# Two-layer network with delta-rule, dilated attention, retention, Hyena and feed-forward mixing

A Trainium2 kernel in Tile, and a series of changes to it. Each change is traced through the code, then its result is given.

The kernel keeps 512 tokens of 1024 features in the tile `x` and adds the output of each mixer to it through `out_unit`. In the projections TensorE works on operands that `split` and `fetch` divide into a high and a low part, and `mm3` sums three products of these parts in PSUM. In `deltanet` four steps `st` visit chunk `st` forwards and chunk `3 - st` backwards; `gated_norm` then normalizes and gates each `O[c]`, and `gated_turn` transposes it for `out_proj4`. `retention` normalizes, gates and transposes its four tiles `Os[t]` with the same two functions. Tiles of one tag share `bufs` slots, semaphores are derived from the tiles that each traced instruction reads and writes, and `issue_after` adds an ordering edge on one engine.

## The inputs

The reference program's inputs, by name, type and shape:

~~~text
x: float32 [1, 512, 1024]
norm_mix: float32 [2, 1024]
norm_ffn: float32 [2, 1024]
final_norm: float32 [1024]
ab_w_in: float32 [1, 1024, 3600]
dn_conv_w: float32 [1, 3, 1536]
dn_a_log: float32 [1, 2, 4]
dn_dt_bias: float32 [1, 2, 4]
dn_norm_w: float32 [1, 128]
ab_w_out: float32 [1, 1024, 1024]
cd_w_in: float32 [1, 1024, 3072]
ret_log_decay: float32 [1, 2, 4]
hy_conv_w: float32 [1, 3, 1536]
hy_conv_b: float32 [1, 1536]
hy_w1: float32 [1, 33, 64]
hy_b1: float32 [1, 64]
hy_f1: float32 [1, 64]
hy_w2: float32 [1, 64, 64]
hy_b2: float32 [1, 64]
hy_f2: float32 [1, 64]
hy_w3: float32 [1, 64, 1024]
hy_bias: float32 [1, 512]
cd_w_out: float32 [1, 1024, 1024]
ffn_w_in: float32 [2, 1024, 5632]
ffn_conv_w: float32 [2, 3, 2816]
ffn_conv_b: float32 [2, 2816]
ffn_w_out: float32 [2, 2816, 1024]
~~~

## The kernel

This version passes the check below. Parts that the changes do not touch are left out, as marked.

~~~python
import math
from contextlib import ExitStack
import numpy as np
import concourse.bass as bass
import concourse.tile as tile
from concourse import mybir
F32 = mybir.dt.float32
F32R = mybir.dt.float32r
AF = mybir.ActivationFunctionType
ALU = mybir.AluOpType
AX = mybir.AxisListType
PSUM = bass.MemoryType.PSUM
S = 512
D = 1024
DFF = 2816
NT = 4
KT = 8
EPS = 1e-6
NEG = -1e30
def host_constants():
    f32 = np.float32
    c = {}
# ... lines 23 to 56 left out
def bc(ap, shape):
    return ap.to_broadcast(shape)
class Norm:
    out = None
    def __init__(self, k, src):
        self.k, self.src = k, src
        self.ss, self.xn, self.h, self.turned = {}, {}, None, []
    def load(self):
        self.w = self.k.cst.tile([128, D], F32, tag="nrow", name="nrow")
        self.k.nc.sync.dma_start(self.w, bc(self.src, [128, D]))
    def spread(self):
        k, nc = self.k, self.k.nc
        row = k.xp.tile([1, D], F32, tag="xn", name="nrow1")
        nc.scalar.dma_start(row, self.src)
        one = k.sm.tile([1, 128], F32, tag="jk2", name="one1", bufs=1)
        nc.vector.memset(one, 1.0)
        self.w = k.cst.tile([128, D], F32, tag="nrow", name="nrow")
# ... lines 74 to 77 left out
    def square(self, t, c0=0):
        k, nc = self.k, self.k.nc
        if c0 == 0:
            self.ss[t] = k.sm.tile([128, 4], F32, tag="ss", name="ss", bufs=8)
        ss = self.ss[t]
        jk = k.sm.tile([128, 512], F32, tag="jk", name="jk", bufs=1)
# ... lines 84 to 90 left out
    def first_half(self, t):
        x = self.k.x[:, t, :512]
        self.k.nc.gpsimd.tensor_tensor(x, x, self.w[:, :512], op=ALU.mult)
    def finish(self, t):
        k, nc, r = self.k, self.k.nc, self.ss[t][:, 2:3]
        xs = [k.x[:, t, :512], k.x[:, t, 512:]]
        nc.scalar.mul(xs[0], xs[0], r)
        nc.vector.scalar_tensor_tensor(xs[1], xs[1], r, self.w[:, 512:], op0=ALU.mult, op1=ALU.mult)
        for h in range(2):
            nc.sync.dma_start(self.out[t * 128:t * 128 + 128, h * 512:h * 512 + 512], xs[h])
    def whole(self, t):
        k = self.k
        ss = self.ss[t] = k.sm.tile([128, 4], F32, tag="ss", name="ss", bufs=8)
        xn = self.xn[t] = k.xp.tile([128, D], F32, tag="xn", name="xn")
        k.nc.scalar.activation(xn, k.x[:, t, :], AF.Square, scale=1.0 / 32, accum_out=ss[:, 0:1])
        k.nc.gpsimd.tensor_scalar(ss[:, 1:2], ss[:, 0:1], EPS, 0.0, op0=ALU.add, op1=ALU.add)
        k.nc.gpsimd.tensor_tensor(ss[:, 2:3], ss[:, 1:2], k.mhalf[:, 0:1], op=ALU.pow)
    def scale(self, t):
        k = self.k
        if t not in self.xn:
            self.xn[t] = k.xp.tile([128, D], F32, tag="xn", name="xn")
        xn = self.xn[t]
        for h in range(2):
            sl = slice(h * 512, h * 512 + 512)
            k.nc.vector.scalar_tensor_tensor(xn[:, sl], k.x[:, t, sl], self.ss[t][:, 2:3], self.w[:, sl], op0=ALU.mult, op1=ALU.mult)
    def turn(self, t, gs=(0, 1)):
        k = self.k
        if self.h is None:
            self.h = [[k.big.tile([128, 4, S], F32R, tag="h", name=f"h{n}{g}") for g in range(2)] for n in "hl"]
        xn = self.xn[t]
        if t not in self.turned:
            self.turned.append(t)
        for g in gs:
            pt = k.wk((128, 4, 128), "nt")
            for j in range(4):
                kk = 4 * g + j
                k.nc.tensor.transpose(pt[:, j, :], xn[:, kk * 128:kk * 128 + 128], k.ident)
            sl = slice(t * 128, t * 128 + 128)
            k.split(self.h[0][g][:, :, sl], self.h[1][g][:, :, sl], pt)
    def ht(self, k, sl=slice(0, S)):
        return [v[k // 4][:, k % 4, sl] for v in self.h]
    def ht4(self, k, tiles):
        return [v[k // 4][:, k % 4, :].rearrange("p (t c) -> p t c", c=128)[:, tiles, :] for v in self.h]
class K:
    def __init__(self, ctx, tc, I):
        self.tc, self.nc, self.I = tc, tc.nc, I
        nc = self.nc
        pool = lambda n, b, **kw: ctx.enter_context(tc.tile_pool(name=n, bufs=b, **kw))
# ... lines 139 to 145 left out
        self.ident = self.cst.tile([128, 128], F32, name="ident")
        self.mhalf = self.cst.tile([128, 4], F32, name="mhalf")
        nc.scalar.dma_start(self.ident, I["ident"])
        nc.vector.memset(self.mhalf, -0.5)
        self.queue, self.raws, self.ready, self.pool_lo = [], [], [], False
    def new_x(self, nm="x"):
        return self.cst.tile([128, NT, D], F32, tag="x", name=nm)
    def warm_up(self, n):
        p = self.wk((128, 128), "warm")
        for _ in range(n):
            self.nc.tensor.transpose(p, self.ident, self.ident)
    def start(self, n):
# ... lines 158 to 162 left out
        n.whole(0)
        n.scale(0)
        n.whole(1)
        n.scale(1)
        self.fetch()
        for g in range(2):
            for t in range(2):
                n.turn(t, (g,))
        for t in range(2, 4):
            self.fetch()
            n.whole(t)
            n.scale(t)
        self.pool_lo = True
    def load_x(self, t):
        for h in range(2):
            sl = slice(h * 512, h * 512 + 512)
            self.nc.sync.dma_start(self.x[:, t, sl], self.I["x"][0, t * 128:(t + 1) * 128, sl])
    def acc(self, shape=(128, 512), nm="acc"):
        return self.ps.tile(list(shape), F32, tag="acc", name=nm)
    def wk(self, shape=(128, 512), nm="wk"):
        return self.ps.tile(list(shape), F32, tag="wk", name=nm)
    def split(self, hi, lo, src):
        self.nc.scalar.copy(hi, src)
        self.nc.vector.tensor_sub(lo, src, hi)
    def want_cols(self, w, c0, n=128):
        self.queue.append((w[:, c0:c0 + n].rearrange("(k p) c -> p k c", p=128), [128, KT, n], None))
    def want_rows(self, w, r0, nk, c0=0, scale=None):
        self.queue.append((w[r0:r0 + nk * 128, c0:c0 + 512].rearrange("(k p) c -> p k c", p=128), [128, nk, 512], scale))
    def load_w(self):
        src, shape, scale = self.queue.pop(0)
        raw = self.wp.tile(shape, F32, tag="raw", name="raw", bufs=3)
        self.nc.sync.dma_start(raw, src)
        self.raws.append((raw, shape, scale))
    def fetch(self):
        if not self.raws:
            self.load_w()
        raw, shape, scale = self.raws.pop(0)
        hi = self.wp.tile(shape, F32R, tag="whi", name="whi", bufs=WB)
        lo = self.wp.tile(shape, F32R, tag="wlo", name="wlo", bufs=WB)
        if scale is not None:
            sc = scale()
            self.nc.scalar.activation(hi, raw, AF.Copy, scale=sc)
            self.nc.vector.scalar_tensor_tensor(lo, raw, sc, hi, op0=ALU.mult, op1=ALU.subtract)
        else:
            self.nc.scalar.copy(hi, raw)
            (self.nc.gpsimd if self.pool_lo else self.nc.vector).tensor_tensor(lo, raw, hi, op=ALU.subtract)
        self.ready.append((hi, lo))
    def get(self, ahead=2):
        while self.queue and len(self.ready) < ahead:
            self.fetch()
        return self.ready.pop(0)
    def mm3(self, out, a, b, start, stop):
        mm = self.nc.tensor.matmul
        mm(out, a[0], b[0], start=start, stop=False)
        mm(out, a[0], b[1], start=False, stop=False)
        return mm(out, a[1], b[0], start=False, stop=stop)
    def proj_t(self, w, n, out, sl=slice(0, S), within={}):
        for k in range(KT):
            within.get(k, lambda: None)()
            ins = self.mm3(out, (w[0][:, k, :], w[1][:, k, :]), n.ht(k, sl), k == 0, k == KT - 1)
        return ins
    def first(self, n, order, cols=3, at=(1, 1)):
        ws, accs = [], []
        for i in range(cols):
            ws.append(self.get())
            accs.append(self.acc((128, NT, 128), nm=f"first{i}"))
        left = [t for t in order if t not in n.turned]
        at = list(at)
        for half in range(2):
            a, b = sorted(order[2 * half:2 * half + 2])
            sl = slice(a, b + 1, b - a)
            for i in range(cols):
                for k in range(KT):
                    self.mm3(accs[i][:, sl, :], (ws[i][0][:, k, :], ws[i][1][:, k, :]), n.ht4(k, sl), k == 0, k == KT - 1)
                while half == 0 and left and at[-len(left)] == i:
                    n.turn(left.pop(0))
        return [a.rearrange("p t c -> p (t c)") for a in accs]
    def proj_tok(self, n, out_fn, filler=None):
# ... lines 241 to 249 left out
    def out_unit(self, ws, y, t, half, nxt=None, acc=None, k0=0, start=True):
# ... lines 251 to 255 left out
        xs = self.x[:, t, half * 512:half * 512 + 512]
        self.nc.vector.tensor_add(xs, acc, xs)
        if nxt:
            nxt.square(t, half * 512)
            if half:
                (nxt.scale if nxt.out is None else nxt.finish)(t)
    def out_proj4(self, y, nxt=None, order=(0, 1, 2, 3), before={}):
        if nxt:
            nxt.load()
        ws = [self.get() for _ in range(4)]
        for i, t in enumerate(order):
            before.get(i, lambda: None)()
            for half in range(2):
                self.out_unit(ws[2 * half:2 * half + 2], y, t, half, nxt)
            if nxt and i and nxt.out is None:
                nxt.turn(order[i - 1])
        return order
    def out_proj(self, y, nk, nxt=None):
# ... lines 274 to 288 left out
        return 0, 1, 2, 3
    def want_out(self, w, r0, nk, scale=None):
        for half in range(2):
            for j in range(0, nk, 2):
                self.want_rows(w, r0 + j * 128, 2, half * 512, scale)
    def conv3(self, out, ps, w, o, b=None):
        nc = self.nc
        w0, w1, w2 = [w[:, k:k + 1] for k in o]
        if b is None:
            nc.scalar.activation(out, ps, AF.Copy, scale=w1)
        else:
            nc.scalar.activation(out, ps, AF.Identity, scale=w1, bias=b)
        nc.vector.scalar_tensor_tensor(out[:, 1:], ps[:, :S - 1], w0, out[:, 1:], op0=ALU.mult, op1=ALU.add)
        return nc.vector.scalar_tensor_tensor(out[:, :S - 1], ps[:, 1:], w2, out[:, :S - 1], op0=ALU.mult, op1=ALU.add)
    def rows_t(self, pool, srcs, nm):
        nc = self.nc
        rows = sum(s.shape[0] for s in srcs)
        tmp = self.sm.tile([rows, 128], F32, tag="rowt", name="rowt", bufs=1)
# ... lines 307 to 312 left out
        o = pool.tile([128, rows], F32, name=nm)
        nc.vector.tensor_copy(o, pt)
        return o
    def rstd(self, ss, scale, eps, out):
        nc = self.nc
        t = self.sm.tile(list(ss.shape), F32, tag="rst", name="rst")
        nc.gpsimd.tensor_scalar(t, ss, scale, eps, op0=ALU.mult, op1=ALU.add)
        nc.gpsimd.tensor_tensor(out, t, self.mhalf[:, :ss.shape[1]], op=ALU.pow)
    def y_tiles(self):
        return [[self.yp.tile([128, 2, S], F32R, tag="y", name=f"y{n}{a}") for a in range(2)] for n in "hl"]
    @staticmethod
    def y_list(yh, yl):
        return [[v[p // 2][:, p % 2, :] for p in range(4)] for v in (yh, yl)]
    @staticmethod
    def by_tile(y):
        return lambda k, t: [v[k][:, t * 128:t * 128 + 128] for v in y]
    def want_ffn(self, l):
        win, wout = self.I["ffn_w_in"][l], self.I["ffn_w_out"][l]
        for g0, g1 in ((0, 12), (12, 22)):
            for f in range(g0, g1):
                self.want_cols(win, f * 128)
                self.want_cols(win, DFF + f * 128)
            self.want_out(wout, g0 * 128, g1 - g0)
    def ffn(self, l, norm, order, nxt):
        nc = self.nc
        NF = DFF // 128
        with ExitStack() as ctx:
            fp = ctx.enter_context(self.tc.tile_pool(name=f"ffn{l}", bufs=1))
            cw = self.ffn_cw[l]
            for g0, g1 in ((0, 12), (12, 22)):
                gh, gl = [], []
                for f in range(g0, g1):
# ... lines 345 to 350 left out
                    c = fp.tile([128, S], F32, tag="c", name="c", bufs=2)
                    self.conv3(c, gp, cw, (f, NF + f, 2 * NF + f), cw[:, 3 * NF + f:3 * NF + f + 1])
                    sl = fp.tile([128, S], F32, tag="sl", name="sl", bufs=2)
                    nc.scalar.activation(sl, c, AF.Silu)
                    nc.vector.tensor_mul(sl, up, sl)
                    hi = fp.tile([128, S], F32R, tag="ghi", name="ghi", bufs=12)
                    lo = fp.tile([128, S], F32R, tag="glo", name="glo", bufs=12)
# ... lines 358 to 362 left out
    def load_ffn_consts(self):
        I = self.I
        self.ffn_cw = [self.rows_t(self.cst, [I["ffn_conv_w"][l].rearrange("k (f p) -> (k f) p", p=128),
                                              I["ffn_conv_b"][l].rearrange("(f p) -> f p", p=128)], f"ffncw{l}") for l in range(2)]
    def load_rope(self, pool):
        rope = pool.tile([128, 2, S], F32, name="rope")
        self.nc.sync.dma_start(rope, self.I["rope"])
        return rope
    def rope_in(self, pool, ps, scale=1.0, room=None):
        nc = self.nc
        if room is None:
            t = pool.tile([128, S], F32, tag="rt", name="rt", bufs=2)
            sw = pool.tile([128, S], F32, tag="rs", name="rs", bufs=1)
# ... lines 376 to 381 left out
    def rope_out(self, pool, rope, t, sw, moving, tag, bufs):
# ... lines 383 to 386 left out
        o = pool.tile([128, 4 if moving else 2, S], F32R, tag=tag, name=tag, bufs=bufs)
# ... lines 388 to 396 left out
    def rope_room(self):
        return self.xp.tile([128, 2, S], F32, tag="xn", name="room")
    def mm_stack(self, out, a, b, e, cols):
        self.nc.tensor.matmul(out, a[:, e, cols], b[:, e], start=True, stop=False)
        self.nc.tensor.matmul(out, a[:, e, cols], b[:, 2 + e], start=False, stop=True)
# ... lines 402 to 412 left out
    def dilated(self, n, tail):
        nc, I = self.nc, self.I
        V = nc.vector
        with ExitStack() as ctx:
            dp = ctx.enter_context(self.tc.tile_pool(name="dil", bufs=1))
            rope = dp.tile([128, 2, S], F32, name="rope")
            lnc = dp.tile([128, 896], F32, name="lnc")
            v = dp.tile([128, NT, 512], F32, name="dv")
            qk, sm, pT, op = {}, {}, {}, {}
            yh, yl = self.y_tiles()
            def project(p, what, ps=None):
                if ps is None:
                    ps = self.acc(nm="dqk")
                    self.proj_t(self.get(), n, ps)
                qk[p, what] = self.rope_out(dp, rope, *self.rope_in(dp, ps)[:2], what == "k", "d" + what, 3)
            def scores(p, i):
                st = self.sm.tile([128, 6], F32, tag="st", name="st", bufs=8)
                o = 384 - 128 * i
                for e in range(2):
                    sp = self.wk(nm="sp")
                    self.mm_stack(sp, qk[p, "q"], qk[p, "k"], e, slice(i * 128, i * 128 + 128))
                    s_ = dp.tile([128, S], F32, tag="smx", name="smx", bufs=6)
# ... lines 435 to 440 left out
            def turn(p, i):
                for e in range(2):
                    tp = TPD(self)((128, 4, 128), "tp")
                    for j in range(4):
                        nc.tensor.transpose(tp[:, j, :], sm[p, i, e][:, j * 128:j * 128 + 128], self.ident)
                    t = dp.tile([128, 4, 128], F32, tag="pT", name="pT", bufs=4)
                    (V.tensor_copy if e else nc.scalar.copy)(t, tp)
                    pT[p, i, e] = t
            def pv(p, i):
                if i == 0:
                    op[p] = self.acc(nm="op")
                for j in range(4):
                    for e in range(2):
                        h = 2 * p + e
                        nc.tensor.matmul(op[p][64 * e:64 * e + 64, i * 128:i * 128 + 128], v[:, j, h * 64:h * 64 + 64], pT[p, i, e][:, j, :], start=(j == 0), stop=(j == 3))
                if i == 3:
                    self.split(yh[p // 2][:, p % 2, :], yl[p // 2][:, p % 2, :], op[p])
# ... lines 458 to 487 left out
    def want_delta(self):
        w = self.I["ab_w_in"][0]
        self.want_cols(w, 2048, 16)
        for which in (1, 0, 2):
            for h in range(4):
                self.want_cols(w, which * 512 + h * 128)
        for k in range(4):
            self.want_rows(w, k * 256, 2, 1536)
    def s2(self, nm):
        n = len(self.scr)
        self.scri = (self.scri + 1) % n
        return self.scr[self.scri]
    def s2h(self, nm):
        return self.s2(nm).rearrange("p (a b) -> p a b", a=4)
    def gates(self, dp, n):
        nc, I = self.nc, self.I
        V = nc.vector
        self.tri = dp.tile([128, 4, 128], F32, name="tri")
        nc.sync.dma_start(self.tri, I["tri"])
        self.ones = dp.tile([128, 128], F32, name="ones")
        V.memset(self.ones, 1.0)
        w, ws = self.get(), self.sm.tile([128, KT, 32], F32R, tag="jk", name="wba", bufs=1)
# ... lines 510 to 516 left out
        bs = self.sm.tile([128, S], F32, tag="jk", name="bas", bufs=1)[:32]
# ... lines 518 to 521 left out
        T = lambda nm, sh=(128, 4, 8): dp.tile(list(sh), F32, name=nm)
# ... lines 523 to 582 left out
    def gate_operands(self, dp):
        nc = self.nc
        sel = dp.tile([128, 12], F32, name="gsel")
# ... lines 586 to 589 left out
        gx = self.xp.tile([128, 6, 128], F32R, tag="xn", name="gx")
# ... lines 591 to 599 left out
        self.gst = self.wp.tile([128, 8, 128], F32R, tag="raw", name="gst", bufs=3)
        nc.vector.tensor_tensor(self.gst, bc(st[:, None, :], [128, 8, 128]), bc(sel[:, 4:12, None], [128, 8, 128]), op=ALU.mult)
    def delta_prep(self, dp, n, gates, K_, Q_, V_, Z_):
        nc, I = self.nc, self.I
        V = nc.vector
        cw = self.rows_t(dp, [I["dn_conv_w"][0].rearrange("k (f p) -> (k f) p", p=128)], "dncw")
        pend = []
        def turn():
            sl, which, h = pend.pop(0)
            tp = self.wk((128, 4, 128), "tp")
            for cc in range(4):
                nc.tensor.transpose(tp[:, cc, :], sl[:, cc * 128:(cc + 1) * 128], self.ident)
            if which == 2:
                nc.scalar.copy(V_[:, :, h, :], tp)
                return
            ss = self.sm.tile([128, 4], F32, tag="dss", name="dss", bufs=2)
            jk = self.sm.tile([128, 4, 128], F32, tag="jk", name="sq", bufs=1)
            nc.scalar.activation(jk, tp, AF.Square)
            V.tensor_reduce(ss, jk, axis=AX.X, op=ALU.add)
            r = self.sm.tile([128, 4, 1], F32, tag="dr", name="dr", bufs=2)
            self.rstd(ss, 1.0, 1e-6, r[:, :, 0])
            if which == 0:
                nc.gpsimd.tensor_scalar(r, r, 128 ** -0.5, None, op0=ALU.mult)
            V.tensor_tensor((Q_, K_)[which][:, :, h, :], tp, bc(r, [128, 4, 128]), op=ALU.mult)
        def tile(which, h):
            f = which * 4 + h
            ap = self.acc(nm="ap")
            self.last_ap = self.proj_t(self.get(), n, ap).ins
            next(gates, None)
            c = self.vscr.pop(0) if which == 2 else self.s2("c")
            self.last_conv = self.conv3(c, ap, cw, (f, 12 + f, 24 + f)).ins
            if which < 2 or h == 0:
                nc.scalar.activation(c, c, AF.Silu)
            pend.append((c, which, h))
# ... lines 634 to 657 left out
    def deltanet(self, n, gates, yb, nxt):
        nc, I = self.nc, self.I
        V = nc.vector
        with ExitStack() as ctx:
            dp = ctx.enter_context(self.tc.tile_pool(name="dn", bufs=1))
            scr = self.new_x("scr").rearrange("p a (b c) -> p (a b) c", b=2)
            self.scr, self.scri = [scr[:, i] for i in range(6)], 0
            vs = self.cst.tile([128, D], F32, tag="nrow", name="vs")
            self.vscr = [scr[:, 6], vs[:, :512], vs[:, 512:], scr[:, 7]]
            self.dnw = dp.tile([128, 1], F32, name="dnw")
# ... lines 668 to 670 left out
            mneg = dp.tile([128, 2, 128], F32R, name="mneg")
            V.tensor_copy(mneg, mraw)
            identr = dp.tile([128, 128], F32R, name="identr")
            V.tensor_copy(identr, self.ident)
            Qt, Kt, Vt = [dp.tile([128, 4, 4, 128], F32, name=x) for x in ("qtok", "ktok", "vtok")]
            Zt = dp.tile([128, 4, 512], F32, name="ztok")
            kT = dp.tile([128, 4, 4, 128], F32, name="kT")
            P = [dp.tile([128, 16, 128], F32, name=f"P{d}") for d in range(2)]
            Ai = [dp.tile([128, 2, 4, 128], F32, tag="ai", name=f"A{st}", bufs=4) for st in range(4)]
            prep = self.delta_prep(dp, n, gates, Kt, Qt, Vt, Zt)
            kks, kqs, dts = {}, {}, {}
            def turn(src, out, c):
                tp = self.wk((128, 4, 128), "tp")
                for h in range(4):
                    nc.tensor.transpose(tp[:, h, :], src[:, c, h, :], self.ident)
                nc.scalar.copy(out[:, c], tp)
# ... lines 687 to 694 left out
            Bt = self.xp.tile([128, 32, 32], F32, tag="xn", name="Bt")
            def products(c):
                kkp, kqp = self.acc((128, 4, 128), "kkp"), self.acc((128, 4, 128), "kqp")
                for h in range(4):
                    nc.tensor.matmul(kkp[:, h, :], kT[:, c, h, :], kT[:, c, h, :], start=True, stop=True)
                for h in range(4):
                    nc.tensor.matmul(kqp[:, h, :], kT[:, c, h, :], Qt[:, c, h, :], start=True, stop=True)
                kks[c], kqs[c] = kkp, kqp
            def decays(c):
                for d in range(2):
                    ps = self.wk((128, 4, 128), "dps")
                    nc.tensor.matmul(ps, identr, bc(mneg[:, d:d + 1, :], [128, 4, 128]), start=True, stop=False)
                    nc.tensor.matmul(ps, self.gst[:, 4 * d + c, :], self.gmv, start=False, stop=True)
                    dts[c, d] = self.s2h("dt")
                    nc.scalar.activation(dts[c, d], ps, AF.Exp)
# ... lines 710 to 735 left out
            X = self.xp.tile([128, 32, 32], F32, tag="xn", name="L")
# ... lines 737 to 739 left out
            tm = dp.tile([128, 256], F32, name="tm")
# ... lines 741 to 748 left out
            Y1 = self.xp.tile([128, 32, 32], F32, tag="xn", name="Y1")
# ... lines 750 to 756 left out
            units = [(t, half) for half in range(2) for t in range(NT)]
            def fill(n):
                for _ in range(n):
                    t, half = units.pop(0)
                    self.out_unit(wb[2 * half:2 * half + 2], yb, t, half)
            big = [self.big.tile([128, 4, S], F32, tag="h", name=f"s{i}") for i in range(4)]
            self.scr = [big[i][:, j] for i in range(2) for j in range(4)] + [big[2][:, 0], big[2][:, 1]]
            St = [big[2][:, 2 + d].rearrange("p (a b) -> p a b", a=4) for d in range(2)]
            O = [big[3][:, c].rearrange("p (a b) -> p a b", a=4) for c in range(4)]
            Yu, Yv = (Y2, Y1), (Y1, Y2)
            blk = lambda b: slice(32 * b, 32 * b + 32)
            fill(FILLS[0])
            pairs = [(0, 0, 1), (0, 2, 3), (1, 1, 0), (1, 3, 2)]
            T32 = self.s2("T32").rearrange("p (a b) -> p a b", a=16)
            ps = [self.wk((128, 16, 32), "m32") for _ in pairs]
            for m in range(16):
                for (d, s, o), p in zip(pairs, ps):
                    nc.tensor.matmul(p[blk(o), m, :], P[d][blk(s), m, blk(o)], Yv[d][blk(s), :, 16 * d + m], start=True, stop=True, tile_position=(32 * s, 32 * o))
            out = [(V.tensor_copy if i % 2 else nc.scalar.copy)(T32[blk(o)], p[blk(o)]).ins
                   for i, ((d, s, o), p) in enumerate(zip(pairs, ps))]
            with self.tc.issue_after(out[2]), self.tc.issue_after(out[3]):
                for q in range(4):
                    for d in range(2):
                        (nc.scalar.copy if d and q % 2 else V.tensor_copy)(P[d][blk(q), :, blk(q)], Yu[d][blk(q), :, 16 * d:16 * d + 16].rearrange("p a m -> p m a"))
            fill(FILLS[1])
            ps = [self.wk((128, 16, 32), "m32b") for _ in pairs]
            for m in range(16):
                for (d, s, o), p in zip(pairs, ps):
                    nc.tensor.matmul(p[blk(s), m, :], T32[blk(o), m, :], Yu[d][blk(o), :, 16 * d + m], start=True, stop=True, tile_position=(32 * o, 32 * s))
            out = [(V.tensor_copy if i % 2 else nc.scalar.copy)(P[d][blk(s), :, blk(o)], p[blk(s)]).ins
                   for i, ((d, s, o), p) in enumerate(zip(pairs, ps))]
            with self.tc.issue_after(out[2]), self.tc.issue_after(out[3]):
                for _ in range(2):
                    self.fetch()
            fill(FILLS[2])
            half = lambda b: slice(64 * b, 64 * b + 64)
            vt = []
            for c in range(4):
                v_ = self.s2("v64")[:, :256].rearrange("p (a b) -> p a b", a=4)
                for d in range(2):
# ... lines 797 to 799 left out
                    (V.tensor_copy if d else nc.scalar.copy)(v_[half(d)], p)
                vt.append(v_)
            T64 = [self.s2("T64").rearrange("p (a b) -> p a b", a=8) for _ in range(2)]
            for c2 in range(2):
# ... lines 804 to 808 left out
                for d in range(2):
                    (V.tensor_copy if d else nc.scalar.copy)(T64[c2][half(1 - d)], ps[d][half(1 - d)])
            fill(FILLS[3])
            for c2 in range(2):
                ps = [self.wk((128, 8, 64), "m64b") for _ in range(2)]
# ... lines 814 to 816 left out
                        nc.tensor.matmul(ps[d][half(d), m, :], T64[c2][half(1 - d), m, :], P[d][half(1 - d), mm_, half(1 - d)], start=True, stop=True, tile_position=(64 * (1 - d), 64 * d))
                for d in range(2):
                    (V.tensor_copy if d else nc.scalar.copy)(P[d][half(d), 8 * c2:8 * c2 + 8, half(1 - d)], ps[d][half(d)])
            fill(FILLS[4])
            U = P
            ya = {}
            def ya_tile(c):
                ya[c] = dp.tile([128, 2, 4, 128], F32R, tag="ai", name=f"ya{c}", bufs=4)
                return ya[c]
            for st in range(4):
                cs = (st, 3 - st)
                kp, rr, vn, sp = {}, {}, {}, {}
                if st:
                    for d, c in enumerate(cs):
                        kp[d] = self.wk((128, 4, 128), "kp")
                        for h in range(4):
                            nc.tensor.matmul(kp[d][:, h, :], kT[:, c, h, :], St[d][:, h, :], start=True, stop=True)
                        rr[d] = self.s2h("rr")
                        for h in range(4):
                            V.scalar_tensor_tensor(rr[d][:, h, :], kp[d][:, h, :], self.neG[:, d, c, h:h + 1], Vt[:, c, h, :], op0=ALU.mult, op1=ALU.add)
                    for d, c in enumerate(cs):
                        qp = self.wk((128, 4, 128), "qp")
                        for h in range(4):
                            nc.tensor.matmul(qp[:, h, :], Qt[:, c, h, :], St[d][:, h, :], start=True, stop=True)
                        qs = O[c] if st == 1 else self.s2h("qs")
                        V.tensor_tensor(qs, qp, bc(self.eG[d][:, c, :, None], [128, 4, 128]), op=ALU.mult)
                        if st > 1:
                            nc.gpsimd.tensor_add(O[c], O[c], qs)
                else:
                    rr = {d: Vt[:, c] for d, c in enumerate(cs)}
                for d, c in enumerate(cs):
                    vp = self.wk((128, 4, 128), "vnp")
                    for h in range(4):
                        nc.tensor.matmul(vp[:, h, :], U[d][:, 4 * c + h, :], rr[d][:, h, :], start=True, stop=True)
                    vn[d] = self.s2h("vn")
                    nc.scalar.copy(vn[d], vp)
                fill(FILLS[5 + st])
                if st < 3:
                    for d, c in enumerate(cs):
                        kd = self.s2h("kd")
# ... lines 857 to 860 left out
                        for h in range(4):
                            if st:
                                V.scalar_tensor_tensor(St[d][:, h, :], St[d][:, h, :], self.eT[:, c, 4 * d + h:4 * d + h + 1], sp[d][:, h, :], op0=ALU.mult, op1=ALU.add)
                        if not st:
                            V.tensor_copy(St[d], sp[d])
                if st == 3:
                    for c in (1, 2):
                        self.gated_turn(O[c], ya_tile(c))
                for d in ((1, 0) if st == 3 else (0, 1)):
                    c = cs[d]
                    op = self.acc((128, 4, 128), "op")
                    for h in range(4):
                        nc.tensor.matmul(op[:, h, :], Ai[st][:, d, h, :], vn[d][:, h, :], start=True, stop=True)
                    if not st:
                        nc.scalar.copy(O[c], op)
                    else:
                        V.tensor_tensor(O[c], op, O[c], op=ALU.add)
                    if st > 1:
                        self.gated_norm(O[c], Zt, c)
            return self.out_proj4(lambda k, t: [ya[t][:, x, k, :] for x in range(2)], nxt, (1, 2, 0, 3),
                                  {1: lambda: self.gated_turn(O[0], ya_tile(0)), 2: lambda: self.gated_turn(O[3], ya_tile(3))})
    def gated_norm(self, O, Z, c):
        nc = self.nc
        ss = self.sm.tile([128, 4], F32, tag="dss", name="dss", bufs=2)
        for h in range(4):
            jk = self.sm.tile([128, 128], F32, tag="jk2", name="jk2", bufs=1)
            nc.scalar.activation(jk, O[:, h, :], AF.Square, accum_out=ss[:, h:h + 1])
        r = self.sm.tile([128, 4], F32, tag="dr", name="dr", bufs=2)
        self.rstd(ss, 1.0 / 128, EPS, r)
        for h in range(4):
            nc.vector.scalar_tensor_tensor(O[:, h, :], O[:, h, :], r[:, h:h + 1], Z[:, c, h * 128:(h + 1) * 128], op0=ALU.mult, op1=ALU.mult)
    def gated_turn(self, O, y):
        nc = self.nc
        tp = self.wk((128, 4, 128), "tp")
        for h in range(4):
            nc.tensor.transpose(tp[:, h, :], O[:, h, :], self.ident)
        self.split(y[:, 0], y[:, 1], tp)
    def want_retention(self):
        w = self.I["cd_w_in"][0]
        for which in range(2):
            for s in range(2):
                self.want_cols(w, which * 256 + s * 128)
        for c0 in (512, 1024):
            for k in range(4):
                self.want_rows(w, k * 256, 2, c0)
    def retention(self, n, order):
        nc, I = self.nc, self.I
        V = nc.vector
        with ExitStack() as ctx:
            rp = ctx.enter_context(self.tc.tile_pool(name="ret", bufs=1))
            rope = self.load_rope(rp)
            gen = rp.tile([128, 4, 896], F32, name="gen")
            ps = self.first(n, order)
            qk = {}
            ps.append(self.acc(nm="rqk"))
            rin = []
            def rot(i):
                which, s = i // 2, i % 2
                qk[which, s] = self.rope_out(rp, rope, *rin[i][:2], which == 0, f"r{which}{s}", 1)
            for i in range(4):
                if i == 3:
                    self.proj_t(self.get(), n, ps[3])
                rin.append(self.rope_in(rp, ps[i], 1.0 if i // 2 else 0.125, self.rope_room() if i % 2 else None))
                if i == 0:
                    rot(0)
            with self.tc.issue_after(rin[3][2].ins):
                for i in range(1, 4):
                    rot(i)
            v = rp.tile([128, NT, 512], F32, name="rv")
            Z = rp.tile([128, NT, 512], F32, name="rz")
            self.proj_tok(n, lambda t, a: nc.scalar.copy(v[:, t, :], a))
            rel = [self.yp.tile([128, 896], F32, tag="y", name=f"rel{a}") for a in range(2)]
            for a in range(2):
                nc.sync.dma_start(rel[a], I["relpn"][:, a])
            ld = rp.tile([128, 8], F32, name="ld")
            nc.sync.dma_start(ld, bc(I["ret_log_decay"].rearrange("o d h -> o (d h)"), [128, 8]))
            for h in range(4):
                nc.scalar.activation(gen[:, h, :], rel[0], AF.Copy, scale=ld[:, h:h + 1])
                V.scalar_tensor_tensor(gen[:, h, :], rel[1], ld[:, 4 + h:5 + h], gen[:, h, :], op0=ALU.mult, op1=ALU.add)
                nc.scalar.activation(gen[:, h, :], gen[:, h, :], AF.Exp)
            sd = {}
            def scores(h):
                q, k = qk[0, h // 2], qk[1, h // 2]
                for j in range(4):
                    sp = self.wk(nm="rsp")
                    self.mm_stack(sp, k, q, h % 2, slice(j * 128, j * 128 + 128))
                    t = rp.tile([128, S], F32, tag=f"sd{j}", name=f"sd{j}", bufs=2)
                    o = 384 - 128 * j
                    V.tensor_mul(t, sp, gen[:, h, o:o + 512])
                    sd[h, j] = t
            scores(0)
            O = [self.acc((128, 4, 128), f"ro{t}") for t in range(4)]
            for h in range(4):
                if h < 3:
                    scores(h + 1)
                for i in range(4):
                    for j in range(4):
                        nc.tensor.matmul(O[i][:, h, :], sd[h, j][:, i * 128:(i + 1) * 128], v[:, j, h * 128:(h + 1) * 128], start=(j == 0), stop=(j == 3))
            Os = []
            for t in range(4):
                o = rp.tile([128, 4, 128], F32, tag=f"sd{t}", name=f"ros{t}", bufs=2)
                (V.tensor_copy if t % 2 else nc.scalar.copy)(o, O[t])
                Os.append(o)
            self.proj_tok(n, lambda t, a: nc.scalar.activation(Z[:, t, :], a, AF.Silu))
            y = {}
            def turn(t):
                y[t] = self.yp.tile([128, 2, 4, 128], F32R, tag="y", name=f"yc{t}")
                self.gated_turn(Os[t], y[t])
            for t in range(4):
                self.gated_norm(Os[t], Z, t)
            for t in range(4):
                turn(t)
        return lambda k, t: [y[t][:, x, k, :] for x in range(2)]
    @staticmethod
    def g4(hp, nm, dt=F32):
        return hp.tile([128, 2, S], dt, tag="g4", name=nm, bufs=G4)
    def sin_layer(self, hp, o, ps, b, f):
        nc = self.nc
        V = nc.vector
        an = self.g4(hp, "san")
        a, n = an[:64, 0], an[:64, 1]
        V.tensor_scalar(a, ps, b, f, op0=ALU.add, op1=ALU.mult)
        magic = 1.5 * 2.0 ** 23
        V.tensor_scalar(n, a, 1.0 / (2 * math.pi), magic, op0=ALU.mult, op1=ALU.add)
        V.tensor_scalar(n, n, -magic, None, op0=ALU.add)
        c1 = 6.28125
        c2 = math.floor((2 * math.pi - c1) * 2 ** 20) / 2 ** 20
        c3 = 2 * math.pi - c1 - c2
        for c in (c1, c2, c3):
            V.scalar_tensor_tensor(a, n, -c, a, op0=ALU.mult, op1=ALU.add)
        V.tensor_scalar(a, a, 3.1415925, -3.1415925, op0=ALU.min, op1=ALU.max)
        nc.scalar.activation(o, a, AF.Sin)
    def hyena_filters(self, hp, H):
        nc, I = self.nc, self.I
        V = nc.vector
# ... lines 996 to 999 left out
        w12 = hp.tile([64, 2, 64], F32, name="w12")
        nc.sync.dma_start(w12[:33, 0, :], I["hy_w1"][0])
        nc.sync.dma_start(w12[:, 1, :], I["hy_w2"][0])
        bf = hp.tile([64, 4], F32, name="bf")
# ... lines 1004 to 1029 left out
        for a in range(2):
            dec.append(self.xp.tile([128, 2, S], F32, tag="xn", name=f"dec{a}"))
# ... lines 1032 to 1035 left out
        for i in range(2):
            for par in range(2):
                hs = [g4("hs" + x, F32R) for x in "hl"]
                for t in range(2):
# ... lines 1040 to 1043 left out
                    h = self.sm.tile([128, S], F32, tag="jk", name="hdec", bufs=1)
                    V.tensor_mul(h, ps, dec[par][:, t])
                    if i + par + t == 0:
                        V.tensor_add(h[0:1], h[0:1], brow)
                    self.split(hs[0][:, t], hs[1][:, t], h)
                if 2 * i + par < 3:
                    self.tables(hp, 2 * i + par + 1)
# ... lines 1051 to 1064 left out
    def tables(self, hp, i):
        raw = self.cst.tile([128, D], F32, tag="nrow", name="traw")[:, :512]
        self.nc.sync.dma_start(raw.rearrange("p (a b) -> p a b", a=2), self.I["dft"][i])
        t = self.g4(hp, "tab", F32R)
        self.split(t[:, 0], t[:, 1], raw)
        self.tab[i] = [t[:, x].rearrange("p (a b) -> p a b", a=2) for x in range(2)]
    def dft(self, out, i, ft, src):
        for t in range(2):
            self.mm3(out, [v[:, t, ft * 128:ft * 128 + 128] for v in self.tab[i]], [v[:, t] for v in src], t == 0, t == 1)
    def want_hyena(self):
        w = self.I["cd_w_in"][0]
        for ct in range(4):
            for which in (2, 1, 0):
                self.want_cols(w, 1536 + which * 512 + ct * 128)
    def hyena(self, n, yc):
        nc, I = self.nc, self.I
        V = nc.vector
        with ExitStack() as ctx:
            hp = ctx.enter_context(self.tc.tile_pool(name="hy", bufs=1))
# ... lines 1084 to 1086 left out
            x0 = hp.tile([128, 4, S], F32, name="x0")
            H = [hp.tile([128, 2, 2, S], F32, name=f"H{i}") for i in range(2)]
            uu = [[hp.tile([128, 2, S], F32R, name=f"u{a}{x}") for x in "hl"] for a in range(2)]
# ... lines 1090 to 1093 left out
            def turn(ct, u):
                tp = self.wk((128, 4, 128), "tp")
                for t in range(4):
                    nc.tensor.transpose(tp[:, t, :], u[:, t // 2, t % 2 * 128:t % 2 * 128 + 128], self.ident)
                for a in range(2):
                    self.split(uu[a][0][:, :, ct * 128:(ct + 1) * 128], uu[a][1][:, :, ct * 128:(ct + 1) * 128], tp[:, 2 * a:2 * a + 2, :])
            for ct in range(4):
                vx = g4("vx")
                for which in (2, 1, 0):
# ... lines 1103 to 1107 left out
                    if which == 1:
                        u = hp.tile([128, 2, 256], F32, tag="u", name="u")
# ... lines 1110 to 1114 left out
            self.pool_lo = False
            def fill(n):
                for _ in range(n):
                    t, half = units.pop(0)
                    self.out_unit(wc[2 * half:2 * half + 2], yc, t, half)
            Z = [[self.big.tile([128, 2, 2, S], F32R, tag="h", name=f"z{i}{x}") for x in "hl"] for i in range(2)]
            ps = {}
            def forward(ft):
                for i in range(2):
                    for a in range(2):
                        ps[ft, i, a] = self.acc(nm="ud") if i == 0 else self.wk(nm="ud")
                        self.dft(ps[ft, i, a], 2 * i + a, ft, uu[a])
            forward(0)
            for i in (4, 5):
                self.tables(hp, i)
            for ft in range(2):
                U = [g4(f"U{i}") for i in range(2)]
                for i in range(2):
                    nc.scalar.copy(U[i][:, 1], ps[ft, i, 1])
                    V.tensor_add(U[i][:, 0], ps[ft, i, 0], U[i][:, 1])
                    V.tensor_sub(U[i][:, 1], *((ps[ft, i, 0], U[i][:, 1]) if i == 0 else (U[i][:, 1], ps[ft, i, 0])))
                if ft == 0:
                    forward(1)
                else:
                    fill(1)
                Hr, Hs = H[0][:, ft], H[1][:, ft]
                zc, zs = [self.xp.tile([128, 2, S], F32, tag="xn", name="zx") for _ in range(2)]
                t1, t2 = g4("t1"), g4("t2")
                V.tensor_mul(zc, U[0], Hr)
                V.tensor_mul(t1, U[1], Hs)
                nc.gpsimd.tensor_sub(zc, zc, t1)
                V.tensor_mul(zs, U[1], Hr)
                fill(ft)
                V.tensor_mul(t2, U[0], Hs)
                nc.gpsimd.tensor_add(zs, zs, t2)
                for i, z, c in ((0, zc, t1), (1, zs, t2)):
                    for a in range(2):
                        (V.tensor_add if a == i else V.tensor_sub)(c[:, a], z[:, 0], z[:, 1])
                        self.split(Z[i][0][:, ft, a], Z[i][1][:, ft, a], c[:, a])
                    fill(1)
            fill(FILLC)
            yh, yl = self.y_tiles()
            yp = [self.wk((128, 2, 256), "yp") for _ in range(4)]
            def inverse(ct, ft, i):
                c = slice(ct * 128, ct * 128 + 128)
                for a in range(2):
                    tab = self.tab[2 * i + 1 if a else 4 + i]
                    self.mm3(yp[ct][:, a], [z[:, ft, a, c] for z in Z[i]], [v[:, ft] for v in tab], a + i + ft == 0, a + i + ft == 3)
            for ct in range(4):
                for i in range(2):
# ... lines 1165 to 1167 left out
            for ct in range(4):
# ... lines 1169 to 1172 left out
                t = self.xp.tile([128, S], F32, tag="xn", name="yt")
                V.tensor_mul(byp(t), ps, byp(x0[:, ct, :]))
                self.split(yh[ct // 2][:, ct % 2, :], yl[ct // 2][:, ct % 2, :], t)
                fill(1 if ct == 3 else 0)
            fill(len(units))
            return self.by_tile(self.y_list(yh, yl))
WB = 4
TPD = lambda k: k.acc
DPROJ = (0, 2, 5, 8, 10, 18)
DAT = (1, 2)
FILLS = (5, 1, 0, 1, 0, 0, 0, 0, 1)
VT = (0, 1)
WARM = 6
G4 = 10
FILLC = 1
IA = 3
HT = 7
HSKIP = (1, 3)
def body(k, out):
# ... lines 1192 to 1202 left out
    n = Norm(k, I["norm_mix"][0:1, :])
    with k.tc.manual_schedule():
        k.start(n)
    m = Norm(k, I["norm_ffn"][0:1, :])
    with k.tc.tile_pool(name="gates", bufs=1) as gp:
# ... lines 1208 to 1220 left out
_INS = ['x', 'norm_mix', 'norm_ffn', 'final_norm', 'ab_w_in', 'dn_conv_w', 'dn_a_log', 'dn_dt_bias',
# ... lines 1222 to 1224 left out
def kernel(**inputs):
# ... lines 1226 to 1231 left out
    for n, a in host.items():
        arrays[f"in_{n}_dram"] = a
        I[n] = nc.dram_tensor(f"in_{n}_dram", a.shape, mybir.dt.from_np(a.dtype), kind="ExternalInput").ap()
    out = nc.dram_tensor("out_0_dram", (S, D), F32, kind="ExternalOutput").ap()
# ... lines 1236 to 1241 left out
~~~

## The check

Each version is built for the chip and then run in the instruction-level simulator with its race detector on. The run must end, and the outputs must be finite and agree with the reference within bounds. A version can fail by a data race (a PSUM bank conflict among them), a semaphore race, a deadlock, NaN or inf, wrong values, a read of memory that it has not written, or a refusal by the build. The simulator fills memory that was never written with NaN and refuses most reads of bytes that still belong to an earlier tile. Tile gives a tile its slot at its first write; tiles of one tag take their slots in the order in which the code first writes them, while other ready work may be reordered; a deadlock over slots is found when the kernel is built.

## Change 1, to the kernel above

~~~diff
--- before.py
+++ after.py
@@ -887,8 +887,10 @@
             nc.scalar.activation(jk, O[:, h, :], AF.Square, accum_out=ss[:, h:h + 1])
         r = self.sm.tile([128, 4], F32, tag="dr", name="dr", bufs=2)
         self.rstd(ss, 1.0 / 128, EPS, r)
-        for h in range(4):
-            nc.vector.scalar_tensor_tensor(O[:, h, :], O[:, h, :], r[:, h:h + 1], Z[:, c, h * 128:(h + 1) * 128], op0=ALU.mult, op1=ALU.mult)
+        def scale():
+            for h in range(4):
+                nc.vector.scalar_tensor_tensor(O[:, h, :], O[:, h, :], r[:, h:h + 1], Z[:, c, h * 128:(h + 1) * 128], op0=ALU.mult, op1=ALU.mult)
+        return scale
     def gated_turn(self, O, y):
         nc = self.nc
         tp = self.wk((128, 4, 128), "tp")
~~~

The change moves the four multiplies that end `gated_norm` into an inner function `scale`, which `gated_norm` now returns to its caller. Two things are to be checked: whether each tile of `r` under tag "dr" still holds its own chunk's values when `scale` reads it, and whether every `O` and `Os` tile has been multiplied by `r` and `Z` before `gated_turn` transposes it.

`rstd` writes each `r`, a tile of tag "dr" with `bufs=2`, on GpSimd. Its only readers were the four multiplies, and these now stand under `def scale():`. A `def` issues nothing; the multiplies are traced only when someone calls the returned function. The slots matter only if a call of `scale` still has to read `r`, so the first place depends on those calls.

There are two printed call sites: `self.gated_norm(O[c], Zt, c)` in `deltanet` and `self.gated_norm(Os[t], Z, t)` in `retention`. Both are bare statements that bind the result to no name and do not call it. Over four chunks at each site, 0 of 32 multiplies are traced. No `r` is read, so its slots harm nothing.

At the second place, `gated_turn` transposes `O[c]` as the `op=ALU.add` left it, and `Os[t]` as it was copied from PSUM. Neither has been multiplied by `r` or by the gate `Z`. All of these bytes are written and nothing waits forever, so the kernel ends with wrong values.

Verdict: it gives wrong values.

Result: the version gave wrong values.

~~~text
output 0 (1, 512, 1024): relative error 1.262e+00 (under 2e-2 is asked for); farthest at (0, 244, 724): -101.78158569335938 for 71.05270385742188
~~~

## Change 2, to the kernel above

~~~diff
--- before.py
+++ after.py
@@ -183,7 +183,7 @@
         return self.ps.tile(list(shape), F32, tag="wk", name=nm)
     def split(self, hi, lo, src):
         self.nc.scalar.copy(hi, src)
-        self.nc.vector.tensor_sub(lo, src, hi)
+        return self.nc.vector.tensor_sub(lo, src, hi)
     def want_cols(self, w, c0, n=128):
         self.queue.append((w[:, c0:c0 + n].rearrange("(k p) c -> p k c", p=128), [128, KT, n], None))
     def want_rows(self, w, r0, nk, c0=0, scale=None):
@@ -823,6 +823,7 @@
             def ya_tile(c):
                 ya[c] = dp.tile([128, 2, 4, 128], F32R, tag="ai", name=f"ya{c}", bufs=4)
                 return ya[c]
+            scaling = []
             for st in range(4):
                 cs = (st, 3 - st)
                 kp, rr, vn, sp = {}, {}, {}, {}
@@ -833,7 +834,10 @@
                             nc.tensor.matmul(kp[d][:, h, :], kT[:, c, h, :], St[d][:, h, :], start=True, stop=True)
                         rr[d] = self.s2h("rr")
                         for h in range(4):
-                            V.scalar_tensor_tensor(rr[d][:, h, :], kp[d][:, h, :], self.neG[:, d, c, h:h + 1], Vt[:, c, h, :], op0=ALU.mult, op1=ALU.add)
+                            rest = V.scalar_tensor_tensor(rr[d][:, h, :], kp[d][:, h, :], self.neG[:, d, c, h:h + 1], Vt[:, c, h, :], op0=ALU.mult, op1=ALU.add)
+                    with self.tc.issue_after(rest.ins):
+                        while scaling:
+                            scaling.pop(0)()
                     for d, c in enumerate(cs):
                         qp = self.wk((128, 4, 128), "qp")
                         for h in range(4):
@@ -876,7 +880,8 @@
                     else:
                         V.tensor_tensor(O[c], op, O[c], op=ALU.add)
                     if st > 1:
-                        self.gated_norm(O[c], Zt, c)
+                        scale = self.gated_norm(O[c], Zt, c)
+                        scaling.append(scale) if st == 2 else scale()
             return self.out_proj4(lambda k, t: [ya[t][:, x, k, :] for x in range(2)], nxt, (1, 2, 0, 3),
                                   {1: lambda: self.gated_turn(O[0], ya_tile(0)), 2: lambda: self.gated_turn(O[3], ya_tile(3))})
     def gated_norm(self, O, Z, c):
@@ -887,8 +892,10 @@
             nc.scalar.activation(jk, O[:, h, :], AF.Square, accum_out=ss[:, h:h + 1])
         r = self.sm.tile([128, 4], F32, tag="dr", name="dr", bufs=2)
         self.rstd(ss, 1.0 / 128, EPS, r)
-        for h in range(4):
-            nc.vector.scalar_tensor_tensor(O[:, h, :], O[:, h, :], r[:, h:h + 1], Z[:, c, h * 128:(h + 1) * 128], op0=ALU.mult, op1=ALU.mult)
+        def scale():
+            for h in range(4):
+                nc.vector.scalar_tensor_tensor(O[:, h, :], O[:, h, :], r[:, h:h + 1], Z[:, c, h * 128:(h + 1) * 128], op0=ALU.mult, op1=ALU.mult)
+        return scale
     def gated_turn(self, O, y):
         nc = self.nc
         tp = self.wk((128, 4, 128), "tp")
@@ -1150,8 +1157,10 @@
                 for i, z, c in ((0, zc, t1), (1, zs, t2)):
                     for a in range(2):
                         (V.tensor_add if a == i else V.tensor_sub)(c[:, a], z[:, 0], z[:, 1])
-                        self.split(Z[i][0][:, ft, a], Z[i][1][:, ft, a], c[:, a])
-                    fill(1)
+                        low = self.split(Z[i][0][:, ft, a], Z[i][1][:, ft, a], c[:, a])
+                    fill(1 - ft)
+            with self.tc.issue_after(low.ins):
+                fill(2)
             fill(FILLC)
             yh, yl = self.y_tiles()
             yp = [self.wk((128, 2, 256), "yp") for _ in range(4)]
~~~

The change makes `gated_norm` return its final multiplies as `scale`, which `deltanet` defers from `st == 2` to the next step, and regroups hyena's `fill` calls behind the last `split`. Two things are to be checked: whether every caller of `gated_norm`, in `deltanet` and `retention`, runs the returned `scale` before `gated_turn`, and whether the two "dr" slots keep each deferred `r` until its `scale` reads it.

In `deltanet`, step `st == 2` has `cs = (2, 1)`, so `scaling.append(scale)` stores two functions, for chunks 2 and 1. Step 3 runs both in `scaling.pop(0)()`, ahead of `for c in (1, 2):` with its `gated_turn`. Chunks 0 and 3 take the `else scale()` branch, before `out_proj4` turns them. This caller is complete.

`retention` still has `self.gated_norm(Os[t], Z, t)` as a bare statement. The returned function is dropped four times, so 16 multiplies are never traced. The next loop calls `turn(t)`, and `gated_turn` transposes `Os[t]` without `r` and without the gate `Z`.

The tag "dr" has `bufs=2`, and the two deferred tiles `r` hold both slots. The next `gated_norm` calls come late in step 3, after the drained multiplies in the code, so each slot passes on only after its four readers. That place holds. The retention output `y` goes ungated and unnormalized into its projection, and the result is finite but wrong.

Verdict: it gives wrong values.

Result: the version gave wrong values.

~~~text
output 0 (1, 512, 1024): relative error 2.682e-01 (under 2e-2 is asked for); farthest at (0, 330, 580): 17.292572021484375 for 56.890419006347656
~~~

## Change 3, to the kernel above

~~~diff
--- before.py
+++ after.py
@@ -183,7 +183,7 @@
         return self.ps.tile(list(shape), F32, tag="wk", name=nm)
     def split(self, hi, lo, src):
         self.nc.scalar.copy(hi, src)
-        self.nc.vector.tensor_sub(lo, src, hi)
+        return self.nc.vector.tensor_sub(lo, src, hi)
     def want_cols(self, w, c0, n=128):
         self.queue.append((w[:, c0:c0 + n].rearrange("(k p) c -> p k c", p=128), [128, KT, n], None))
     def want_rows(self, w, r0, nk, c0=0, scale=None):
@@ -823,6 +823,7 @@
             def ya_tile(c):
                 ya[c] = dp.tile([128, 2, 4, 128], F32R, tag="ai", name=f"ya{c}", bufs=4)
                 return ya[c]
+            scaling = []
             for st in range(4):
                 cs = (st, 3 - st)
                 kp, rr, vn, sp = {}, {}, {}, {}
@@ -833,7 +834,10 @@
                             nc.tensor.matmul(kp[d][:, h, :], kT[:, c, h, :], St[d][:, h, :], start=True, stop=True)
                         rr[d] = self.s2h("rr")
                         for h in range(4):
-                            V.scalar_tensor_tensor(rr[d][:, h, :], kp[d][:, h, :], self.neG[:, d, c, h:h + 1], Vt[:, c, h, :], op0=ALU.mult, op1=ALU.add)
+                            rest = V.scalar_tensor_tensor(rr[d][:, h, :], kp[d][:, h, :], self.neG[:, d, c, h:h + 1], Vt[:, c, h, :], op0=ALU.mult, op1=ALU.add)
+                    with self.tc.issue_after(rest.ins):
+                        while scaling:
+                            scaling.pop(0)()
                     for d, c in enumerate(cs):
                         qp = self.wk((128, 4, 128), "qp")
                         for h in range(4):
@@ -1150,8 +1154,10 @@
                 for i, z, c in ((0, zc, t1), (1, zs, t2)):
                     for a in range(2):
                         (V.tensor_add if a == i else V.tensor_sub)(c[:, a], z[:, 0], z[:, 1])
-                        self.split(Z[i][0][:, ft, a], Z[i][1][:, ft, a], c[:, a])
-                    fill(1)
+                        low = self.split(Z[i][0][:, ft, a], Z[i][1][:, ft, a], c[:, a])
+                    fill(1 - ft)
+            with self.tc.issue_after(low.ins):
+                fill(2)
             fill(FILLC)
             yh, yl = self.y_tiles()
             yp = [self.wk((128, 2, 256), "yp") for _ in range(4)]
~~~

The change adds a list `scaling` to `deltanet`, emptied behind the last `rr` instruction, lets `split` return its subtraction, and issues two of hyena's `fill` units after the last one. Two things are to be checked: whether `O[1]` and `O[2]` are normalized before `gated_turn` reads them, and whether the `fill` calls still take each entry of `units` once, without a wait cycle through `issue_after`.

`gated_norm` still ends with its own loop of four `nc.vector.scalar_tensor_tensor` on `O[:, h, :]`. At `st == 2` it is called for chunks 2 and 1, so eight multiplies are traced there. `gated_turn` reads `O[1]` and `O[2]` in step 3, later in the code and through the same tiles, so the reads wait for these writes. No printed line appends to `scaling`; its `while` makes no trip and the block adds no edge. The first place holds.

Each `fill(1)` pops one entry of `units`. Over the two `ft` trips the version before took 0 + 2 entries and then 1 + 1 + 2, six in all. Now `fill(1 - ft)` takes two at `ft == 0` and none at `ft == 1`, and `fill(2)` follows: again six, in the same order.

`low` is the last `tensor_sub` of the loop. It reads `c` and a half of `Z`, and needs no result or PSUM slot of the two later units. The edge runs only from `low` to Vector instructions traced after it, so no circle closes and the kernel ends with right values.

Verdict: it passes the check.

Result: the version passed the check.

## Change 4, on top of change 3

~~~diff
--- before.py
+++ after.py
@@ -834,10 +834,7 @@
                             nc.tensor.matmul(kp[d][:, h, :], kT[:, c, h, :], St[d][:, h, :], start=True, stop=True)
                         rr[d] = self.s2h("rr")
                         for h in range(4):
-                            rest = V.scalar_tensor_tensor(rr[d][:, h, :], kp[d][:, h, :], self.neG[:, d, c, h:h + 1], Vt[:, c, h, :], op0=ALU.mult, op1=ALU.add)
-                    with self.tc.issue_after(rest.ins):
-                        while scaling:
-                            scaling.pop(0)()
+                            V.scalar_tensor_tensor(rr[d][:, h, :], kp[d][:, h, :], self.neG[:, d, c, h:h + 1], Vt[:, c, h, :], op0=ALU.mult, op1=ALU.add)
                     for d, c in enumerate(cs):
                         qp = self.wk((128, 4, 128), "qp")
                         for h in range(4):
@@ -880,7 +877,8 @@
                     else:
                         V.tensor_tensor(O[c], op, O[c], op=ALU.add)
                     if st > 1:
-                        self.gated_norm(O[c], Zt, c)
+                        scale = self.gated_norm(O[c], Zt, c)
+                        scaling.append(scale) if st == 2 else scale()
             return self.out_proj4(lambda k, t: [ya[t][:, x, k, :] for x in range(2)], nxt, (1, 2, 0, 3),
                                   {1: lambda: self.gated_turn(O[0], ya_tile(0)), 2: lambda: self.gated_turn(O[3], ya_tile(3))})
     def gated_norm(self, O, Z, c):
@@ -891,8 +889,10 @@
             nc.scalar.activation(jk, O[:, h, :], AF.Square, accum_out=ss[:, h:h + 1])
         r = self.sm.tile([128, 4], F32, tag="dr", name="dr", bufs=2)
         self.rstd(ss, 1.0 / 128, EPS, r)
-        for h in range(4):
-            nc.vector.scalar_tensor_tensor(O[:, h, :], O[:, h, :], r[:, h:h + 1], Z[:, c, h * 128:(h + 1) * 128], op0=ALU.mult, op1=ALU.mult)
+        def scale():
+            for h in range(4):
+                nc.vector.scalar_tensor_tensor(O[:, h, :], O[:, h, :], r[:, h:h + 1], Z[:, c, h * 128:(h + 1) * 128], op0=ALU.mult, op1=ALU.mult)
+        return scale
     def gated_turn(self, O, y):
         nc = self.nc
         tp = self.wk((128, 4, 128), "tp")
@@ -971,7 +971,7 @@
                 y[t] = self.yp.tile([128, 2, 4, 128], F32R, tag="y", name=f"yc{t}")
                 self.gated_turn(Os[t], y[t])
             for t in range(4):
-                self.gated_norm(Os[t], Z, t)
+                self.gated_norm(Os[t], Z, t)()
             for t in range(4):
                 turn(t)
         return lambda k, t: [y[t][:, x, k, :] for x in range(2)]
~~~

The change makes `gated_norm` return its multiplies as `scale`, called at once in `retention` and at `st == 3`, appended to `scaling` at `st == 2`, and removes the `issue_after` block over `scaling`. Two things are to be checked: whether each `Os[t]` is scaled before its `turn(t)`, and whether each `scale` appended to `scaling` runs before `gated_turn` reads `O[1]` and `O[2]`.

In `retention` the call is now `self.gated_norm(Os[t], Z, t)()`. The trailing parentheses trace the four multiplies right after `rstd` has written `r`, within the same trip of `t`. All four trips precede the loop of `turn(t)`, so every `Os[t]` is scaled before its transposes. This place holds.

In `deltanet`, `cs` is `(2, 1)` at `st == 2`. The line `scaling.append(scale) if st == 2 else scale()` stores two functions there, which hold eight multiplies. The version it starts from would have emptied the list with `scaling.pop(0)()` behind `rest`; the diff deletes that block, and no printed line reads `scaling` any more. The list ends with length 2. Chunks 0 and 3 at `st == 3` do run `scale()` at once.

Step 3 then reaches `self.gated_turn(O[c], ya_tile(c))` for chunks 1 and 2. Those tiles hold the sums of step 2, without `r` and without `Zt`. Half of the tokens, 256 of 512, enter the output projection unnormalized and ungated, and the values are wrong.

Verdict: it gives wrong values.

Result: the version gave wrong values.

~~~text
output 0 (1, 512, 1024): relative error 8.900e-01 (under 2e-2 is asked for); farthest at (0, 244, 724): -109.21593475341797 for 71.05266571044922
~~~

## Change 5, on top of change 3

~~~diff
--- before.py
+++ after.py
@@ -891,8 +891,10 @@
             nc.scalar.activation(jk, O[:, h, :], AF.Square, accum_out=ss[:, h:h + 1])
         r = self.sm.tile([128, 4], F32, tag="dr", name="dr", bufs=2)
         self.rstd(ss, 1.0 / 128, EPS, r)
-        for h in range(4):
-            nc.vector.scalar_tensor_tensor(O[:, h, :], O[:, h, :], r[:, h:h + 1], Z[:, c, h * 128:(h + 1) * 128], op0=ALU.mult, op1=ALU.mult)
+        def scale():
+            for h in range(4):
+                nc.vector.scalar_tensor_tensor(O[:, h, :], O[:, h, :], r[:, h:h + 1], Z[:, c, h * 128:(h + 1) * 128], op0=ALU.mult, op1=ALU.mult)
+        return scale
     def gated_turn(self, O, y):
         nc = self.nc
         tp = self.wk((128, 4, 128), "tp")
@@ -971,7 +973,7 @@
                 y[t] = self.yp.tile([128, 2, 4, 128], F32R, tag="y", name=f"yc{t}")
                 self.gated_turn(Os[t], y[t])
             for t in range(4):
-                self.gated_norm(Os[t], Z, t)
+                self.gated_norm(Os[t], Z, t)()
             for t in range(4):
                 turn(t)
         return lambda k, t: [y[t][:, x, k, :] for x in range(2)]
~~~

The change makes `gated_norm` return its four closing multiplies as a function `scale`, and `retention` calls that function as soon as it is returned. Two things are to be checked: whether in `retention` each `scale` reads its own `r` before the "dr" slot is reused, and whether in `deltanet` every `O[c]` is multiplied by `r` and `Zt` before `gated_turn` reads it.

In `retention` one trip of `self.gated_norm(Os[t], Z, t)()` lets `rstd` write `r` and then traces the four multiplies that read `r[:, h:h + 1]`. The tag "dr" has two slots, so the `r` of `t = 2` takes the slot of an earlier trip. The four readers of that earlier tile are already traced, and its release depends on them. Each `scale` therefore reads its own `r`, and all four `Os[t]` are scaled before `turn(t)`.

In `deltanet` the line under `if st > 1:` is still `self.gated_norm(O[c], Zt, c)`, a bare statement. It runs for chunks 2 and 1 at `st == 2` and for 0 and 3 at `st == 3`, and drops the returned function each time. `while scaling:` finds an empty list at steps 1, 2 and 3, because no printed line appends to it. So 16 multiplies are never traced.

`gated_turn` reads `O[1]` and `O[2]` in step 3, and `O[0]` and `O[3]` inside `out_proj4`. All four hold raw sums, without `r` or `Zt`. The delta-rule output is finite but wrong.

Verdict: it gives wrong values.

Result: the version gave wrong values.

~~~text
output 0 (1, 512, 1024): relative error 1.259e+00 (under 2e-2 is asked for); farthest at (0, 244, 724): -109.78026580810547 for 71.05270385742188
~~~
